# A change to a kernel

A Trainium2 kernel in raw Bass. Each change is traced through the code before it is run; then its result is given, and at the end why.

## The inputs

From the reference program:

~~~python
D_MODEL = 1024
BATCH = 1
SEQ = 512
DEPTH = 2
CHUNK = 64
N_MIXERS = 4
RMS_EPS = 1e-6
A_HEADS = 16
A_HEAD_DIM = D_MODEL // A_HEADS
A_WIDTH = A_HEADS * A_HEAD_DIM
A_LEFT_CHUNKS = 8
A_BAND = (A_LEFT_CHUNKS + 1) * CHUNK
A_MAX_REL = 256
A_REL_SIZE = (CHUNK - 1) + A_MAX_REL + 1
SG_FF = 6 * D_MODEL
SG_HALF = SG_FF // 2
SG_GROUPS = 8
SG_WINDOW = 128
GLA_HEADS = 4
GLA_KEY_WIDTH = D_MODEL // 2
GLA_VALUE_WIDTH = D_MODEL
GLA_DK = GLA_KEY_WIDTH // GLA_HEADS
GLA_DV = GLA_VALUE_WIDTH // GLA_HEADS
GLA_GATE_RANK = 16
GLA_TAU = 16.0
GLA_IN_WIDTH = 2 * GLA_KEY_WIDTH + 2 * GLA_VALUE_WIDTH + GLA_GATE_RANK
SB_HEADS = 16
SB_HEAD_DIM = D_MODEL // SB_HEADS
SB_WIDTH = SB_HEADS * SB_HEAD_DIM
SB_BLOCK = 128
FFN_HIDDEN = 4 * D_MODEL
DEPTH_2 = 1
ATTN_WIDTH = 512
N_HEADS = 8
HEAD_DIM = 64
N_KV_GROUPS = 2
HEADS_PER_GROUP = N_HEADS // N_KV_GROUPS
KV_WIDTH = N_KV_GROUPS * HEAD_DIM
CMP_LEN = 32
CMP_STRIDE = 16
CMP_HIDDEN = 256
SEL_BLOCK = 64
SEL_TOPN = 16
def setup_inputs(seed=0):
    out = dict(first_inputs(seed))
    for name, value in second_inputs(seed + 1).items():
        if name != "x":
            out[name + "_2"] = value
    return out
def setup_inputs(seed=0):
    import zlib
    import numpy as np
    out = dict(_drawn_inputs(seed))
    spreads = {}
    factors = {'norm_mix': 3.529,
     'a_q_gain': 8.0,
     'a_k_gain': 8.0,
     'a_rel_bias': 3.118,
     'b_v_gain': 6.637,
     'b_b_s': 5.618,
     'b_ada_2': 8.0,
     'norm_g_2': 8.0,
     'q_norm_g_2': 8.0,
     'k_cmp_norm_g_2': 21.679,
     'k_slc_norm_g_2': 8.0,
     'k_win_norm_g_2': 8.0,
     'cmp_pos_k_2': 8.0,
     'cmp_pos_v_2': 8.0,
     'cmp_w1_k_2': 6.278,
     'cmp_w2_k_2': 6.613,
     'ssm_a_re_2': 64.0,
     'ssm_a_im_2': 64.0,
     'ssm_log_dt_2': 64.0,
     'ssm_b_re_2': 64.0,
     'ssm_b_im_2': 64.0,
     'ssm_c_re_2': 64.0,
     'ssm_c_im_2': 64.0,
     'glu_w_2': 3.521,
     'glu_b_2': 200.0}
    for name, (base, spread) in spreads.items():
        noise = np.random.default_rng([zlib.crc32(name.encode()), seed]).standard_normal(out[name].shape)
        drawn = base * np.exp(spread * noise) if base else spread * noise
        out[name] = __import__('jax').numpy.asarray(drawn.astype(out[name].dtype))
    for name, factor in factors.items():
        out[name] = (out[name] * factor).astype(out[name].dtype)
    return out
~~~

## The kernel

This version passes the check below. Parts that the changes do not touch are left out, as marked.

~~~python
import concourse.bass as bass
from concourse import mybir
from concourse.alu_op_type import AluOpType as ALU
from contextlib import ExitStack
import math
F32 = mybir.dt.float32
F32R = mybir.dt.float32r
ACT = mybir.ActivationFunctionType
AX = mybir.AxisListType
P = 128
T = 512
D = 1024
KT = D // P
TT = T // P
HT = T // 2
SLAB = 2048
BIG = 1e30
EPS = 1e-6
N_QKV = 12
N_AOUT = 4
N_FFN = 32
N_BV = 12
N_BUO = 24
QUARTERS = 4
CHUNKS = 3
S_QKV = 0
S_AOUT = S_QKV + N_QKV
S_FFN0 = S_AOUT + N_AOUT
S_BV = S_FFN0 + N_FFN
S_BUO = S_BV + N_BV
S_FFN1 = S_BUO + N_BUO
S_HQ = S_FFN1 + N_FFN
S_HKV = S_HQ + 2
S_HCR = S_HKV + 2
S_HCK = S_HCR + 2
S_HCV = S_HCK + 3
S_HU = S_HCV + 4
S_HGLU = S_HU + 2
S_HOUT = S_HGLU + 1
N_SLABS = S_HOUT + 4
ADA_TILES = 48
ADA2_TILES = 24
N_ADA = 2 * ADA_TILES + ADA2_TILES
ADA_FIRST = 12
ADA_QKV = 16
A_HEADS, HD = 16, 64
SG_HALF, SG_GROUPS = 3072, 8
H_HEADS, H_GROUPS, N_BR = 8, 2, 3
CMP_N, CMP_PAD = 31, 32
G_ALL, CH, ST, L = 32, 16, 64, 8
NCH = T // L
GB = 8
NBLK = G_ALL // GB
TAPS = L + 1
ZPAD = (L - 1) * CH
S5_IN = 3 * GB + 4 * GB * CH + 2
TAB = dict(Hc=GB * TAPS * CH, Hs=GB * TAPS * CH, Gt=GB * 2 * P, Er=GB * NCH, Ei=GB * NCH, r8=GB)
TAB_W = sum(TAB.values())
def program(nc, I, out, tab_d, tz_d):
    ctx = ExitStack()
    with ctx:
        sems = {}
        def sem(name):
            if name not in sems:
                sems[name] = ctx.enter_context(nc.semaphore(name))
            return sems[name]
        def sb(name, shape, dt=F32):
            return ctx.enter_context(nc.sbuf_tensor(name, shape, dt))
        ARENA = nc.sbuf_base + 31 & ~31
        placed = [0]
        def at(name, offset, shape, dt=F32):
            size = 4 * math.prod(shape[1:])
            assert ARENA + offset + size <= nc.sbuf_usable_end, (name, offset, size)
            return nc.alloc_sbuf_tensor_at(name, shape, dt, offset=ARENA + offset)
        def seq(name, shape, dt=F32):
            o = placed[0]
            placed[0] += 4 * math.prod(shape[1:]) + 31 & ~31
            return at(name, o, shape, dt)
        K = 1024
# ... lines 80 to 107 left out
        acc = at("acc", 38 * K, [P, T])
        sq_x = at("sq_x", 40 * K, [P, 2, T])
        PRE_AT = 16 * K, 48 * K, 48 * K, 101 * K, 70 * K
# ... lines 111 to 181 left out
        PAR = ["xr", "th", "kk", "r1", "sn", "cs", "h2", "nr", "d2", "fr", "fs", "t1", "t2", "t3", "er", "ei"]
# ... lines 183 to 197 left out
        def parts(tile, sizes):
            o, cut = 0, {}
            for name, n in sizes.items():
                cut[name] = tile[:, o:o + n]
                o += n
            return cut
        def tables(tile):
            cut = parts(tile, TAB)
            return {name: v if name == "r8" else v.rearrange("p (g n) -> p g n", g=GB) for name, v in cut.items()}
# ... lines 207 to 211 left out
        U = at("U", 125 * K, [NCH, G_ALL, L * CH])
        UT = at("UT", 80 * K, [P, G_ALL, NCH])
# ... lines 214 to 226 left out
        ps = [ctx.enter_context(nc.psum_tensor(f"ps{b}", [P, 512], F32)) for b in range(8)]
        block = ctx.enter_context(nc.Block())
        class Count:
            def __init__(self):
                self.at, self.turn, self.reg = {}, {}, None
            def __call__(self, name, more=0):
                n = self.at.get(name, 0) + more
                return n if self.reg is None or not self.turn.get(name) else self.reg * self.turn[name] + n
            def add(self, name, n=1):
                self.at[name] = self.at.get(name, 0) + n
                return self(name)
            def base(self, name):
                return self.at.get(name, 0)
            def loop(self, eng, turns, turn):
                self.turn, before = turn, dict(self.at)
                with eng.Fori(0, turns) as reg:
                    self.reg = reg
                    yield reg
                for name, n in self.at.items():
                    assert n - before.get(name, 0) == turn.get(name, 0), (name, n - before.get(name, 0), turn.get(name, 0))
                    self.at[name] = before.get(name, 0) + turns * turn.get(name, 0)
                self.reg, self.turn = None, {}
        def ps_of(c):
            return ps[c.base("bank") % 8]
        def wait(eng, name, value):
            if not isinstance(value, int) or value > 0:
                eng.wait_ge(sem(name), value)
        A_WALK = [("p", 0), ("p", 1), ("x", 0), ("p", 2), ("x", 1), ("p", 3), ("x", 2), ("v", 0), ("x", 3)]
        UNITS_A = [(h, it) for h in range(A_HEADS) for it in range(TT)]
        UNITS_H = [(i, g, it, br) for i in range(4) for g in range(H_GROUPS) for it in range(TT) for br in range(N_BR)]
        NUA, NUH = len(UNITS_A), len(UNITS_H)
        class Side:
            def __init__(self, per, uses):
                self.per, self.uses, self.steps = per, uses, -(-KT // per) + 1
            def tiles(self, s):
                u, r = divmod(s, self.steps)
                return (u, range(r * self.per, min(KT, (r + 1) * self.per))) if u < 2 * self.uses else (0, ())
            def copy(self, s):
                u, r = divmod(s, self.steps)
                return u if r == self.steps - 1 and u < 2 * self.uses else None
            def slab(self, s):
                return s % (self.uses * self.steps) == 0 and s < 2 * self.uses * self.steps
        SIDE_A, SIDE_H = Side(3, TT), Side(2, 2)
        U_STEP, U_USES = 22, 12
        def u_use(s):
            v, r = divmod(s - U_STEP, 3)
            return v if r == 0 and 0 <= v < U_USES else None
        @block.sync
        def _(sp):
            q = ADA_FIRST // 4
            for i in range(4):
                sp.dma_start(ada_first[:, q * i:q * (i + 1), :], I["ada"][q * i:q * (i + 1)].rearrange("k p d -> p k d"))\
                  .then_inc(sem(f"first_in{i}"), 16)
                if i == 1:
                    for name, tile in (("xT", xT), ("ident", ident), ("norm_g", norm_g), ("mod_b", mod_b), ("aqk_g", aqk_g),
                                       ("bv_g", bv_g)):
                        sp.dma_start(tile[:], I[name]).then_inc(sem("consts_in"), 16)
            for s in range(2):
                sp.dma_start(w_raw[:, s, :], I["slabs"][s]).then_inc(sem(f"raw_in{s}"), 16)
            with sp.Fori(1, N_SLABS // 2) as i:
                for s in range(2):
                    sp.wait_ge(sem("lo_done"), i * 2 + (s - 1))
                    sp.dma_start(w_raw[:, s, :], I["slabs"][i * 2 + s]).then_inc(sem(f"raw_in{s}"), 16)
            for m in range(KT):
                sp.wait_ge(sem("x_final"), m + 1)
                sp.dma_start(out[:, m, :], xT[:, m, :]).then_inc(sem("stored"), 16)
            sp.wait_ge(sem("stored"), 16 * KT)
        @block.gpsimd
        def _(gp):
            for s in range(2):
                gp.dma_start(cond[:, s, :], I["c"][s:s + 1, :].to_broadcast([P, D])).then_inc(sem("c_in"), 16)
            gp.memset(ones[:], 1.0).then_inc(sem("ones_set"), 1)
            gp.memset(eps[:], EPS).then_inc(sem("ones_set"), 1)
            def ada(k0, k1):
                for k in range(k0, k1):
                    if k >= ADA_FIRST + 2:
                        gp.wait_ge(sem("ada_used"), k - 1)
                    gp.dma_start(ada_raw[:, k % 2, :], I["ada"][k]).then_inc(sem(f"ada_in{k % 2}"), 16)
            ada(ADA_FIRST, 16 + ADA_QKV)
            gp.wait_ge(sem("acc_free"), 4 + 4 * len(A_WALK))
            for h in range(A_HEADS + 2):
                if h < A_HEADS:
                    if h >= 3:
                        gp.wait_ge(sem("s_done"), TT * (h - 2))
                    gp.dma_start(a_bias[:, h % 3, :], I["a_bias"][h]).then_inc(sem(f"bias_in{h % 3}"), 16)
                if h >= 2:
                    ada(16 + ADA_QKV + h - 2, 16 + ADA_QKV + h - 1)
            with gp.Fori(0, ADA_TILES // 2) as i:
                for s in range(2):
                    gp.wait_ge(sem("ada_used"), i * 2 + (ADA_TILES + s - 1))
                    gp.dma_start(ada_raw[:, s, :], I["ada"][i * 2 + (ADA_TILES + s)]).then_inc(sem(f"ada_in{s}"), 16)
            gp.wait_ge(sem("slab_used"), S_BV)
            gp.dma_start(b_ws[:], I["b_ws"]).then_inc(sem("bws_in"), 16)
            gp.dma_start(b_bs[:], I["b_bs"][0:1].to_broadcast([P, SG_GROUPS, P])).then_inc(sem("bws_in"), 16)
            gp.wait_ge(sem("slab_used"), S_FFN1)
            tiles = ADA2_TILES // QUARTERS
            with gp.Fori(0, NBLK) as blk:
                gp.dma_start(s5_in[:], I["s5_in"][blk]).then_inc(sem("s5_in"), 16)
                gp.dma_start(dsk[:], I["dsk"][blk]).then_inc(sem("s5_in"), 16)
                for j in range(tiles):
                    gp.wait_ge(sem("ada_used"), blk * tiles + (2 * ADA_TILES + j - 1))
                    gp.dma_start(ada_raw[:, j % 2, :], I["ada"][blk * tiles + (2 * ADA_TILES + j)]).then_inc(sem(f"ada_in{j % 2}"), 16)
                gp.wait_ge(sem("ktp_done"), blk + 1)
                for j in range(L):
                    gp.dma_start(tz_d[blk][CH * j:CH * (j + 1)], KTp[:, :, ZPAD - CH * j:ZPAD - CH * j + L * CH])\
                      .then_inc(sem("s5_stored"), 16)
                gp.wait_ge(sem("tab_done"), blk + 1)
                gp.dma_start(tab_d[blk], s5_tab[:]).then_inc(sem("s5_stored"), 16)
            gp.wait_ge(sem("ada_used"), N_ADA)
            gp.wait_ge(sem("s5_stored"), 16 * (L + 1) * NBLK)
            small = [("h_cmask", h_cmask), ("h_flag", h_flag), ("cos", cos), ("sin", sin), ("qg_b", qg_b), ("kg_b", kg_b),
                     ("wg", wg), ("posT", posT), ("w2c", w2c), ("kcg_b", kcg_b), ("h_mask", h_mask), ("glu_b", glu_b)]
            for name, tile in small:
                gp.dma_start(tile[:], I[name]).then_inc(sem("h_in"), 16)
            for b in range(NBLK):
                if b == 0:
                    gp.wait_ge(sem("side_free"), 2 * (SIDE_A.uses + SIDE_H.uses) + U_USES)
                elif b == 1:
                    gp.wait_ge(sem("ho_done"), NUH)
                else:
                    gp.wait_ge(sem("y_mm"), 2 * (b - 1))
                gp.dma_start(s5_t[b % 2][:], tab_d[b]).then_inc(sem(f"tab_in{b % 2}"), 16)
                gp.dma_start(Tz[b % 2][:], tz_d[b]).then_inc(sem(f"tab_in{b % 2}"), 16)
        @block.tensor
        def _(pe):
            c = Count()
            mm = nc.tensor.matmul
            def bank(full=False):
                wait(pe, "acc_free", c("bank", -7))
                b = ps_of(c)
                c.add("bank")
                return b
            def three(o, w, x, start, stop, weights_move=False):
                for n, (a, b) in enumerate(((0, 0), (0, 1), (1, 0))):
                    l, r = (x[a], w[b]) if weights_move else (w[a], x[b])
                    last = mm(o, l, r, start=start and n == 0, stop=stop and n == 2)
                return last
            def slab_t(x, nk=KT, tiles=2, ready=None, first=True, final=True, after=None, banks=None, n=T):
                s = c.base("slab") % 2
                wait(pe, "lo_done", c("slab", 1))
                for m in range(tiles):
                    b = banks[m] if banks else bank()
                    for k in range(nk):
                        if ready and m == 0:
                            pe.wait_ge(sem(ready[0]), c(ready[1], k + 1))
                        cols = slice((k * tiles + m) * P, (k * tiles + m + 1) * P)
                        last = three(b[:, 0:n], (w_hi[s][:, cols], w_lo[s][:, cols]), (x[0](k), x[1](k)),
                                     first and k == 0, final and k == nk - 1)
# ... lines 375 to 380 left out
            def tile_of(hi, lo):
                return (lambda k: hi[:, k, :]), (lambda k: lo[:, k, :])
            H = tile_of(h_hi, h_lo)
            def panel_natural():
                bs = [bank() for _ in range(TT)]
                for half in range(2):
                    s = c.base("slab") % 2
                    wait(pe, "lo_done", c("slab", 1))
                    for t in range(TT):
                        ts = slice(t * P, (t + 1) * P)
                        for kk in range(4):
                            k, cols = 4 * half + kk, slice(kk * 512, (kk + 1) * 512)
                            last = three(bs[t][:], (w_hi[s][:, cols], w_lo[s][:, cols]), (h_hi[:, k, ts], h_lo[:, k, ts]),
                                         k == 0, k == KT - 1, weights_move=True)
                        if t == TT - 1:
                            last.then_inc(sem("slab_used"), 1)
# ... lines 397 to 400 left out
            def reserve(half):
                norm_banks[half] = c.base("bank") + 1, bank(), bank()
            def sums(half):
                n = c.base("tails") - 1
                pe.wait_ge(sem("nsq"), 12 * n + 8 + 4 * half)
                pe.wait_ge(sem("nacc"), 9 * n + 6 + 3 * half)
                b = norm_banks[half][1]
                for t in range(2):
                    ts = slice(HT * half + t * P, HT * half + (t + 1) * P)
                    mm(b[:, t:t + 1], acc[:, ts], ones[:, 0:1], start=True, stop=False)
                    last = mm(b[:, t:t + 1], sq7[:, ts], ones[:, 0:1], start=False, stop=True)
                last.then_inc(sem("nsum"), 1)
            def spread(half):
                n, _, b = norm_banks[half]
                pe.wait_ge(sem("acc_free"), n)
                for t in range(2):
                    j = 2 * half + t
                    last = mm(b[:, t * P:(t + 1) * P], rstd[:, j:j + 1].to_broadcast([P, P]), ident[:], start=True, stop=True)
                last.then_inc(sem("nbc"), 1)
                c.add("halves")
            h_seen = [0]
            def h_ready(half, k):
                n = KT * (c.base("norms") * 2 + half) + k + 1
                if h_seen[0] < n:
                    pe.wait_ge(sem("nlo"), n)
                    h_seen[0] = n
            def half_tiles(x, half, ready, beside):
                for j in range(2):
                    s = (c.base("slab") + j) % 2
                    wait(pe, "lo_done", c("slab", 1 + j))
                    for m in range(2):
                        b = bank()
                        for k in range(KT):
                            ready(k)
                            cols, ts = slice((k * 2 + m) * P, (k * 2 + m + 1) * P), slice(HT * half, HT * half + HT)
                            last = three(b[:, 0:HT], (w_hi[s][:, cols], w_lo[s][:, cols]), (x[0](k)[:, ts], x[1](k)[:, ts]),
                                         k == 0, k == KT - 1)
# ... lines 438 to 447 left out
                def beside(j, m, k):
                    if (j, m, k) == (0, 0, 4):
                        sums(0)
                    if (j, m, k) == (0, 1, 2):
                        spread(0)
# ... lines 453 to 455 left out
            def head():
                def beside(j, m, k):
                    if (j, m, k) == (0, 0, KT - 1):
                        sums(1)
                    if (j, m, k) == (0, 1, 5):
                        spread(1)
                reserve(1)
                half_tiles(H, 0, lambda k: h_ready(0, k), beside)
                half_tiles(H, 1, lambda k: h_ready(1, k), lambda j, m, k: None)
                c.add("norms")
            def head_natural(beside=True):
                if beside:
                    reserve(1)
                for half in range(2):
                    bs = [bank(), bank()]
                    for j in range(2):
                        s = (c.base("slab") + j) % 2
                        wait(pe, "lo_done", c("slab", 1 + j))
                        for t in range(2):
                            ts = slice(HT * half + t * P, HT * half + (t + 1) * P)
# ... lines 476 to 488 left out
            def transposes(src, signal, parts=P):
                b, col = bank(), 0
                for a in src:
                    w = a.shape[0]
                    last = nc.tensor.transpose(b[0:a.shape[-1], col:col + w], a, ident[0:w, 0:w])
                    col += w
                last.then_inc(sem(signal), 1)
            def attention(units, score, value, pre, extra=lambda s: None):
                U = len(units)
                for s in range(U + 4):
                    if s < U:
                        if s >= 3:
                            pe.wait_ge(sem(pre + "s_done"), s - 2)
                        q, k, n = score(units[s])
                        mm(ps[s % 3][:, 0:n], q, k, start=True, stop=True).then_inc(sem(pre + "s_full"), 1)
                    u = s - 3
                    if 0 <= u < U:
# ... lines 506 to 527 left out
            def side(plan, s, pair):
                u, ks = plan.tiles(s)
                sl = c.base("slab") % 2
                if plan.slab(s):
                    wait(pe, "lo_done", c("slab", 1))
                for k in ks:
                    if k == 0:
                        wait(pe, "side_free", base[0])
                        base[0] += 1
                    o, w, x, move = pair(u, k, sl)
# ... lines 538 to 595 left out
            def score_a(u):
                h, it = u
                r = slice(HD * (h % 2), HD * (h % 2) + HD)
                return a_qT[r, h // 2, it * P:(it + 1) * P], a_kT[r, h // 2, 0:P * (it + 1)], P * (it + 1)
            def value_a(u, j):
                if u == (8, 0):
                    pe.wait_ge(sem("side_free"), 2 * TT)
                return a_v[:, j, u[0] * HD:(u[0] + 1) * HD]
            def pair_a(u, k, sl):
                t, cols = u % TT, slice(k * 256, (k + 1) * 256)
                return (ps[7][:, 0:256], (w_hi[sl][:, cols], w_lo[sl][:, cols]),
                        (h_hi[:, k, t * P:(t + 1) * P], h_lo[:, k, t * P:(t + 1) * P]), True)
# ... lines 608 to 620 left out
                    def mix(m):
                        gm = KT * ch + 2 * s + m
                        if gm == 0:
                            pe.wait_ge(sem("bv_scaled"), TT)
                        b = bank()
                        for t in range(TT):
                            last = mm(b[:, t * P:(t + 1) * P], b_v[:, t, gm * P:(gm + 1) * P], b_ws[:, gm // 3, :], start=True, stop=True)
                        last.then_inc(sem("mix_full"), 1)
# ... lines 629 to 674 left out
            def score_h(u):
                i, g, it, br = u
                r, ts = slice(HD * g, HD * g + HD), slice(it * P, (it + 1) * P)
                if br == 0:
                    return hq[r, i, ts], kcT[r, :], CMP_PAD
                return hqr[r, i, ts], hk[r, br - 1, 0:P * (it + 1)], P * (it + 1)
            def value_h(u, j):
                i, g, it, br = u
                return vc[:, g, :] if br == 0 else hv[:, j, (br - 1) * P + g * HD:(br - 1) * P + (g + 1) * HD]
            def pair_h(u, k, sl):
                cols = slice((2 * k + u % 2) * P, (2 * k + u % 2 + 1) * P)
                return ps[7][:], (w_hi[sl][:, cols], w_lo[sl][:, cols]), (h_hi[:, k, :], h_lo[:, k, :]), False
# ... lines 687 to 708 left out
            def states(blk):
                t = tables(s5_t[blk % 2])
                pe.wait_ge(sem(f"tab_in{blk % 2}"), 32 * (blk // 2 + 1))
                for q in range(2):
                    b = bank()
                    for g in range(GB):
                        last = mm(b[:, g * NCH:(g + 1) * NCH], t["Gt"][:, g, q * P:(q + 1) * P], UT[:, blk * GB + g, :], start=True, stop=True)
                    last.then_inc(sem("x_full"), 1)
# ... lines 717 to 741 left out
        def _(act):
            c = Count()
            A = nc.scalar.activation
            def split():
                n = c.base("split")
                if c.reg is None and n >= N_SLABS:
                    return
                s = n % 2
                act.wait_ge(sem(f"raw_in{s}"), (c("split", -s) if c.reg is None else c("split", -s)) * 8 + 16)
                wait(act, "slab_used", c("split", -1))
                A(w_hi[s][:], w_raw[:, s, :], ACT.Copy).then_inc(sem("hi_done"), 1)
                c.add("split")
            def full(m, tiles=2):
                if m == tiles - 1:
                    act.wait_ge(sem("slab_used"), c("slab", 1))
                else:
                    act.wait_ge(sem("acc_full"), c.add("full"))
                b = ps_of(c)
                c.add("bank")
                return b
            def skip_t(tiles=2):
                split()
                c.add("full", tiles - 1)
                c.add("bank", tiles)
                c.add("slab")
            def natural(use):
                split()
                c.add("slab")
                natural_end(use)
            def natural_end(use):
                split()
                for t in range(TT):
                    use(t, full(t, TT)) if use else (c.add("bank"), c.add("full", t < TT - 1))
                c.add("slab")
            def head_natural(use):
                head()
                c.add("slab")
                for t in range(2):
                    use(t, full(t, TT))
                split()
                for t in range(2, TT):
                    use(t, full(t, TT))
                c.add("slab")
            def square(o, half):
                act.wait_ge(sem("acc_free"), c("bank"))
                i = o if half is None else o + 3 * half
                ts = slice(0, T) if half is None else slice(HT * half, HT * half + HT)
                if o == 0:
                    to = acc[:]
                elif o == KT - 1:
                    to = sq7[:, ts]
                else:
                    wait(act, "nacc", 9 * (c.base("tails") - 1) + i - 2)
                    to = sq_x[:, i % 2, 0:T if half is None else HT]
                A(to, xT[:, o, ts], ACT.Square).then_inc(sem("nsq"), 1)
            def tail(stage=None):
                c.add("tails")
# ... lines 799 to 820 left out
            def root(half):
                b = ps_of(c)
                c.add("bank", 2)
                if c.base("tails"):
                    act.wait_ge(sem("nsum"), 2 * c.base("tails") - 1 + half)
                else:
                    act.wait_ge(sem("nsum0"), KT)
                A(stat[:, 2 * half:2 * half + 2], b[:, 0:2], ACT.Sqrt, bias=eps[:], scale=1.0 / D).then_inc(sem("nstd"), 1)
            SHIFT = 0, 24, 48, 72, 96
            def high_norm(half, work=None):
                i = c.base("tails")
                n, ts = 2 * i + half, slice(HT * half, HT * half + HT)
                for k in range(KT):
                    if k < KT - 1:
                        act.wait_ge(sem("npre"), (KT - 1) * n + k + 1)
                    else:
                        act.wait_ge(sem("acc_free"), c("bank"))
                    A(h_hi[:, k, ts], pre[i][:, k % 4, :], ACT.Identity, bias=mod[:, SHIFT[i] + k:SHIFT[i] + k + 1]).then_inc(sem("nhi"), 1)
                    if work and k == 3:
                        work()
            def head():
                split()
                root(1)
                high_norm(1)
            def side(plan, s, place):
                if plan.slab(s):
                    split()
                u = plan.copy(s)
                if u is not None:
                    if u % plan.uses == plan.uses - 1:
                        c.add("slab")
                        act.wait_ge(sem("slab_used"), c("slab"))
                    else:
                        act.wait_ge(sem("acc_full"), c.add("full"))
                    o = place(u)
                    A(o, ps[7][:, 0:o.shape[-1]], ACT.Copy).then_inc(sem("side_free"), 1)
            def u_copy(v):
                act.wait_ge(sem("u_full"), v + 1)
                if v < 8:
                    o = U[:, 8 * (v // 2):8 * (v // 2) + 8, 64 * (v % 2):64 * (v % 2) + 64].rearrange("n g (j c) -> n j g c", c=CH)
                    A(o, ps[7][0:NCH, :].rearrange("n (j g c) -> n j g c", j=4, g=8), ACT.Copy).then_inc(sem("side_free"), 1)
                else:
                    A(UT[:, 8 * (v - 8):8 * (v - 8) + 8, :], ps[7][:].rearrange("p (g n) -> p g n", n=NCH), ACT.Copy).then_inc(sem("side_free"), 1)
# ... lines 864 to 887 left out
            def s5_stage(s):
# ... lines 889 to 891 left out
                elif s == 1:
                    act.wait_ge(sem("ang_done"), c("blk", 1))
                    wait(act, "s5_stored", c("blk") * (16 * (L + 1)))
                    A(par["r1"][:], par["xr"][:], ACT.Exp).then_inc(sem("trig_done"), 1)
                    A(tab["r8"], par["xr"][:], ACT.Exp, scale=float(L)).then_inc(sem("trig_done"), 1)
# ... lines 897 to 909 left out
            def ffn(stage=None):
                turn = dict(slab=8, split=8, bank=24 if stage else 16, full=8, blk=1 if stage else 0)
                for part in range(3):
                    for _ in (c.loop(act, QUARTERS - 2, turn) if part == 1 else range(1)):
                        if part == 0:
                            head()
                            for g in range(8):
# ... lines 917 to 921 left out
                                b = full(1 if g in (5, 7) else 0)
                                A(relu[:, g % 2, 0:HT], b[:, 0:HT], ACT.Relu).then_inc(sem("relu_done"), 1)
                                if g:
                                    high_half(g - 1, 1)
# ... lines 926 to 949 left out
            def high_half(g, behind):
                ts = slice(HT * (g // 4), HT * (g // 4) + HT)
                act.wait_ge(sem("acc_free"), c("bank", -behind))
                A(hid_hi[:, g % 4, ts], relu2[:, g % 2, 0:HT], ACT.Copy).then_inc(sem("hid_hi_done"), 1)
            def high(g, behind):
                act.wait_ge(sem("acc_free"), c("bank", -behind))
                A(hid_hi[:, g, :], relu2[:, g % 2, :], ACT.Copy).then_inc(sem("hid_hi_done"), 1)
# ... lines 957 to 961 left out
            for k in range(KT):
                if k >= 2:
                    act.wait_ge(sem("nsum0"), k - 1)
                A(sq_x[:, k % 2, :], xT[:, k, :], ACT.Square).then_inc(sem("nsq0"), 1)
            split()
            root(0)
# ... lines 968 to 970 left out
            for kind, p in A_WALK:
                if kind == "p":
                    def square_a(t, b):
                        wait(act, "a_red", p)
                        A(a_sq[:, t, :], b[:], ACT.Square).then_inc(sem("a_sq_done"), 1)
                    natural(square_a)
# ... lines 977 to 995 left out
            for ch in range(CHUNKS):
                for s in range(4):
                    split()
                    for m in range(2):
                        b = full(m)
                        wait(act, "acc_free", c("bank", -1))
                        A(b_u[:], b[:], ACT.Gelu).then_inc(sem("bu_done"), 1)
                        c.add("bank")
# ... lines 1004 to 1012 left out
            def square_q(t, b):
                A(h_sq[:, t, :], b[:], ACT.Square).then_inc(sem("h_sq_done"), 1)
            act.wait_ge(sem("s5_stored"), 16 * (L + 1) * NBLK)
            head_natural(square_q)
            act.wait_ge(sem("h_red"), 1)
# ... lines 1018 to 1021 left out
            def square_k(t, b):
                A(h_t1[:, t, :, :], b[:, 0:256].rearrange("p (a b) -> p a b", b=32), ACT.Square).then_inc(sem("h_sq_done"), 1)
# ... lines 1024 to 1050 left out
            for i in range(4):
                act.wait_ge(sem("hxo_gated"), i + 1)
                A(o_hi[:, i, :], h_gate[:, i % 2, :], ACT.Copy).then_inc(sem("hxo_hi"), 1)
                c.add("bank")
            for blk in range(NBLK):
                c.add("bank", 2)
                for q in range(2):
# ... lines 1058 to 1077 left out
        def _(dve):
            c = Count()
            V = nc.vector
            tt, ts_, stt, cp = V.tensor_tensor, V.tensor_scalar, V.scalar_tensor_tensor, V.tensor_copy
            def step(ins, *more):
                for i in (ins, *more):
                    i.then_inc(sem("dve_step"), 1)
                    c.add("step")
                dve.wait_ge(sem("dve_step"), c("step"))
            def split():
                n = c.base("split")
                if c.reg is None and n >= N_SLABS:
                    return
                s = n % 2
                dve.wait_ge(sem("hi_done"), c("split", 1))
                tt(w_lo[s][:], w_raw[:, s, :], w_hi[s][:].bitcast(F32), ALU.subtract).then_inc(sem("lo_done"), 1)
                c.add("split")
            def full(m, tiles=2):
                if m == tiles - 1:
                    dve.wait_ge(sem("slab_used"), c("slab", 1))
                else:
                    dve.wait_ge(sem("acc_full"), c.add("full"))
                b = ps_of(c)
                c.add("bank")
                return b
            def free(ins, n=1):
                ins.then_inc(sem("acc_free"), n)
            def freed():
                dve.wait_ge(sem("acc_free"), c("bank"))
            def ada(n, which):
                for _ in range(n):
                    o, s = c.base("ada") - ada_base[0], c.base("ada") % 2
                    first = c.reg is None and c.base("ada") < ADA_FIRST
                    if first:
                        dve.wait_ge(sem(f"first_in{c.base('ada') * 4 // ADA_FIRST}"), 16)
                    else:
                        dve.wait_ge(sem(f"ada_in{s}"), c("ada", -s - ADA_FIRST) * 8 + 16)
                    w = ada_first[:, c.base("ada"), :] if first else ada_raw[:, s, :]
                    V.tensor_tensor_reduce(out=w, in0=w, in1=cond[:, which, :], scale=1.0, scalar=0.0, op0=ALU.mult, op1=ALU.add,
                                           accum_out=mod_s[:, o:o + 1]).then_inc(sem("ada_used"), 1)
                    c.add("ada")
            ada_base = [0]
            def ada_put():
                n, first = c.base("ada") - ada_base[0], c("ada", ada_base[0] - c.base("ada"))
                dve.wait_ge(sem("ada_used"), c("ada"))
                tt(mod[:, bass.ds(first, n)], mod_s[:, 0:n], mod_b[:, bass.ds(first, n)], ALU.add).then_inc(sem("mod_done"), 1)
                c.add("mod")
                dve.wait_ge(sem("mod_done"), c("mod"))
                ada_base[0] = c.base("ada")
            def residual(g, extra=lambda s: None):
                for s in range(4):
                    split()
                    extra(s)
                    for m in range(2):
                        o = 2 * s + m
                        b = full(m)
                        free(stt(xT[:, o, :], b[:], mod[:, g + o:g + o + 1], xT[:, o, :], ALU.mult, ALU.add))
                    c.add("slab")
            def add_square(o, half=None):
                n, i = c.base("tails") - 1, o + 3 * (half or 0)
                ts = slice(0, T) if half is None else slice(HT * half, HT * half + HT)
                dve.wait_ge(sem("nsq"), 12 * n + 1 + o + 4 * (half or 0))
                wait(dve, "nacc", 9 * n + i - 1)
                tt(acc[:, ts], acc[:, ts], sq_x[:, i % 2, 0:T if half is None else HT], ALU.add).then_inc(sem("nacc"), 1)
            def residual_half(g, o, half):
                b = full(o % 2 if half else 0)
                ts = slice(HT * half, HT * half + HT)
                free(stt(xT[:, o, ts], b[:, 0:HT], mod[:, g + o:g + o + 1], xT[:, o, ts], ALU.mult, ALU.add))
                if half and o % 2:
                    c.add("slab")
            def tail(g, extra=lambda s: None):
                c.add("tails")
                for s in range(2):
                    split()
                    extra(s)
                    for m in range(2):
                        o = 2 * s + m
                        b = full(m)
                        free(stt(xT[:, o, :], b[:], mod[:, g + o:g + o + 1], xT[:, o, :], ALU.mult, ALU.add))
                        if o >= 2:
                            add_square(o - 1)
                    c.add("slab")
                split()
                extra(2)
                for o in range(4, KT):
                    residual_half(g, o, 0)
                    add_square(o - 1, 0 if o > 4 else None)
                    if o == 4:
                        extra(3)
                    if o == 5:
                        scales()
                invert(0)
                apply(0, split)
                for o in range(4, KT):
                    residual_half(g, o, 1)
                    if o > 4:
                        add_square(o - 1, 1)
            SHIFT = 0, 24, 48, 72, 96
            def scales():
                i = c.base("tails")
                step(stt(mod_a[:], mod[:, SHIFT[i] + 8:SHIFT[i] + 16], 1.0, norm_g[:, i, :], ALU.add, ALU.mult))
            def invert(half):
                r = slice(2 * half, 2 * half + 2)
                dve.wait_ge(sem("nstd"), 2 * c.base("tails") + half + 1)
                free(V.reciprocal(rstd[:, r], stat[:, r]))
                c.add("bank")
            def apply(half, work=None):
                i = c.base("tails")
                n, ts, sh = 2 * i + half, slice(HT * half, HT * half + HT), SHIFT[i]
                dve.wait_ge(sem("nbc"), n + 1)
                b = ps_of(c)
                c.add("bank")
                for k in range(KT + 2):
                    if k < KT:
                        if k >= 4:
                            dve.wait_ge(sem("nlo"), KT * n + k - 3)
                        ins = stt(pre[i][:, k % 4, :], xT[:, k, ts], mod_a[:, k:k + 1], b[:, 0:HT], ALU.mult, ALU.mult)
                        if k < KT - 1:
                            ins.then_inc(sem("npre"), 1)
                        else:
                            free(ins)
                    if k >= 2:
                        o = k - 2
                        dve.wait_ge(sem("nhi"), KT * n + o + 1)
                        stt(h_lo[:, o, ts], pre[i][:, o % 4, :], mod[:, sh + o:sh + o + 1], h_hi[:, o, ts].bitcast(F32), ALU.add, ALU.subtract)\
                            .then_inc(sem("nlo"), 1)
                    if work and k == 5:
                        work()
            def head():
                split()
                invert(1)
                apply(1)
            def natural(use, tiles=0):
                split()
                c.add("slab")
                ada(tiles, 0)
                natural_end(use)
            def natural_end(use):
                split()
                for t in range(TT):
                    use(t, full(t, TT))
                c.add("slab")
            def head_natural(use):
                head()
                c.add("slab")
                for t in range(2):
                    use(t, full(t, TT))
                split()
                for t in range(2, TT):
                    use(t, full(t, TT))
                c.add("slab")
            def attention(units, width, mask, combine, pre, plan):
                U = len(units)
                S = a_s if pre == "" else h_s
# ... lines 1232 to 1248 left out
            def ffn(g, tiles, which, stage=None):
                turn = dict(slab=8, split=8, bank=24 if stage else 16, full=8, hid=KT, ada=tiles, mod=1, blk=1 if stage else 0)
                share = [(tiles * (s + 1)) // 8 - tiles * s // 8 for s in range(8)]
                steps = c.base("step")
                for part in range(3):
                    if part == 1:
                        turn["step"] = c.base("step") - steps
                    ada_base[0] = c.base("ada")
                    for _ in (c.loop(dve, QUARTERS - 2, turn) if part == 1 else range(1)):
                        quarter(g, share, which, part == 0, part == 2, stage)
            def quarter(g, share, which, first, last, stage):
                def beside(s):
                    if stage:
                        stage(s)
                    ada(share[s], which)
                def behind(s):
                    beside(4 + s)
                    if s == 3:
                        ada_put()
# ... lines 1268 to 1310 left out
            def low_half(o):
                ts = slice(HT * (o // 4), HT * (o // 4) + HT)
                dve.wait_ge(sem("hid_hi_done"), c("hid", o + 1))
                tt(hid_lo[:, o % 4, ts], relu2[:, o % 2, 0:HT], hid_hi[:, o % 4, ts].bitcast(F32), ALU.subtract)\
                    .then_inc(sem("hid_lo_done"), 1)
            def low(o):
                dve.wait_ge(sem("hid_hi_done"), c("hid", o + 1))
                tt(hid_lo[:, o, :], relu2[:, o % 2, :], hid_hi[:, o, :].bitcast(F32), ALU.subtract).then_inc(sem("hid_lo_done"), 1)
            p_ = {k: v[:] for k, v in par.items()}
            p_.update((k, s5_i[k]) for k in ("ar", "ai", "dt"))
            def m_(o, a, b, op=ALU.mult):
                return tt(p_[o], p_[a], p_[b], op)
            def over(a, n):
                return a.unsqueeze(2).to_broadcast([P, GB, n])
            def taps(a, n):
                return a.unsqueeze(2).to_broadcast([P, GB, n, CH])
            def power(a, n):
                return a[:, 0:n, :].rearrange("p n g -> p g n").unsqueeze(3).to_broadcast([P, GB, n, CH])
            def four(z, n):
                return z[:, :, 0:n * CH].rearrange("p g (n c) -> p g n c", c=CH)
            def angles():
                MAGIC, C1 = 12582912.0, 6.28125
                C2 = 2 * math.pi - C1
                PI_DOWN = 3.1415925
                dve.wait_ge(sem("dt_done"), c("blk", 1))
                step(m_("xr", "ar", "dt"), m_("th", "ai", "dt"))
                step(ts_(p_["kk"], p_["th"], 1 / (2 * math.pi), MAGIC, ALU.mult, ALU.add))
                step(ts_(p_["kk"], p_["kk"], MAGIC, None, ALU.subtract))
                step(stt(p_["t1"], p_["kk"], -C1, p_["th"], ALU.mult, ALU.add))
                step(stt(p_["th"], p_["kk"], -C2, p_["t1"], ALU.mult, ALU.add))
                ts_(p_["th"], p_["th"], PI_DOWN, -PI_DOWN, ALU.min, ALU.max).then_inc(sem("ang_done"), 1)
# ... lines 1342 to 1375 left out
            def h_cos():
                wait(dve, "s5_stored", c("blk") * (16 * (L + 1)))
                step(tt(four(t_a, TAPS), taps(s5_i["Co"], TAPS), power(Lr1, TAPS), ALU.mult))
                dve.wait_ge(sem("gt_done"), c("blk") * 4 + 4)
                free(tt(four(t_b, TAPS), taps(s5_i["Cx"], TAPS), power(Ls1, TAPS), ALU.mult), 4)
                c.add("bank", 4)
                freed()
                tt(tab["Hc"], t_a[:], t_b[:], ALU.add).then_inc(sem("hc_done"), 1)
                dve.wait_ge(sem("hc_done"), c("blk", 1))
# ... lines 1385 to 1417 left out
            def s5_stage(s):
                if s in S5_STAGES:
                    S5_STAGES[s]()
# ... lines 1421 to 1453 left out
            def mask_a(u):
                h, it = u
                if it == 0:
                    dve.wait_ge(sem(f"bias_in{h % 3}"), 16 * (h // 3 + 1))
                return a_bias[:, h % 3, P * (TT - 1 - it):T]
            def combine_a(u, unit):
                h, it = unit
                dve.wait_ge(sem("o_full"), u + 1)
                ts_(a_o[:, it, h * HD:(h + 1) * HD], ps[5 + u % 2][:, 0:HD], row_inv[:, u % 8:u % 8 + 1], None, ALU.mult).then_inc(sem("o_done"), 1)
                if it == 1:
                    ada(1, 0)
                if it == TT - 1 and h % 8 == 7:
                    ada_put()
# ... lines 1467 to 1480 left out
                def sq(t, b):
                    dve.wait_ge(sem("bv_done"), TT * p + t + 1)
                    v = b_v[:, t, p * 512:(p + 1) * 512]
                    free(V.tensor_tensor_reduce(out=b[:], in0=v, in1=v, scale=1.0, scalar=0.0, op0=ALU.mult, op1=ALU.add,
                                                accum_out=vss[:, t, p:p + 1]))
# ... lines 1486 to 1513 left out
            N_SMALL = 12
# ... lines 1515 to 1529 left out
            def rope(src, dst, heads, signal):
                x = src[:].rearrange("p t (h d) -> p t h d", d=HD)
                o = dst[:].rearrange("p t (h d) -> p t h d", d=HD)
                x1, x2, o1, o2 = x[:, :, :, 0:32], x[:, :, :, 32:HD], o[:, :, :, 0:32], o[:, :, :, 32:HD]
                co = cos[:].unsqueeze(2).to_broadcast([P, TT, heads, 32])
                si = sin[:].unsqueeze(2).to_broadcast([P, TT, heads, 32])
                a, b = h_t1[:, :, 0:heads, :], h_t2[:, :, 0:heads, :]
                step(tt(a, x1, co, ALU.mult), tt(b, x2, si, ALU.mult))
                step(tt(o1, a, b, ALU.subtract))
                step(tt(a, x2, co, ALU.mult), tt(b, x1, si, ALU.mult))
                tt(o2, a, b, ALU.add).then_inc(sem(signal), 1)
                dve.wait_ge(sem(signal), 1)
# ... lines 1542 to 1564 left out
            def half(tile, k):
                split()
                for m in range(2):
                    b = full(m)
                    free(cp(tile[:, 2 * k + m, :], b[:]))
                c.add("slab")
            def blocks(kind):
                ins = []
                src = crT[:, kind, :].rearrange("p (n l) -> p l n", l=16)
                for lp in range(2):
                    for g in range(H_GROUPS):
                        r = slice(HD * g, HD * g + HD)
                        for half_ in range(2):
                            ins.append(tt(bl[HD * lp:HD * lp + HD, 8 * half_:8 * half_ + 8, CMP_PAD * g:CMP_PAD * g + CMP_N],
                                          src[r, :, half_:half_ + CMP_N].rearrange("p (a b) n -> p a b n", b=2)[:, :, lp, :],
                                          posT[r, kind, 16 * half_:16 * half_ + 16].rearrange("p (a b) -> p a b", b=2)[:, :, lp].unsqueeze(2)
                                          .to_broadcast([HD, 8, CMP_N]), ALU.add))
                step(*ins)
            def split_blocks(kind):
                step(cp(bl_hi[:], bl[:]))
                tt(bl_lo[:], bl[:], bl_hi[:].bitcast(F32), ALU.subtract).then_inc(sem("bl_done"), 1)
                dve.wait_ge(sem("bl_done"), kind + 1)
# ... lines 1587 to 1637 left out
            def mask_h(u):
                i, g, it, br = u
                return h_cmask[:, it, :] if br == 0 else h_mask[:, P * (TT - 1 - it):T]
# ... lines 1641 to 1670 left out
            def y_free(blk):
                dve.wait_ge(sem("yn_gelu"), 2 * blk + 2)
                free(V.engine_nop(), 2)
                c.add("bank", 2)
# ... lines 1675 to 1726 left out
def kernel(**inputs):
# ... lines 1728 to 1732 left out
    def natural(w):
        K, N = w.shape
        return w.reshape(K // 512, 4, 128, N // 512, 512).transpose(3, 0, 2, 1, 4).reshape(-1, 128, SLAB)
    def transposed(w):
        K, N = w.shape
        return w.reshape(8, 128, N // 256, 256).transpose(2, 1, 0, 3).reshape(-1, 128, SLAB)
    def down(w, parts):
        return [transposed(x) for x in np.split(w, parts, axis=0)]
    def ffn(l):
        up = np.split(transposed(a["ffn_w1"][l]), QUARTERS)
        return [x for pair in zip(up, down(a["ffn_w2"][l], QUARTERS)) for x in pair]
# ... lines 1744 to 1763 left out
    ada = lambda m: m.T.reshape(-1, 128, D)
    A = {"slabs": slabs, "ada": np.concatenate([ada(a["ada_w"][0]), ada(a["ada_w"][1]), ada(a["w_ada_2"][0])]),
# ... lines 1766 to 1769 left out
         "aqk_g": np.stack([np.tile(a["a_q_gain"][0], 2), np.tile(a["a_k_gain"][0], 2)], 1),
# ... lines 1771 to 1792 left out
    A["posT"] = np.tile(np.stack([a["cmp_pos_k_2"][0].T, a["cmp_pos_v_2"][0].T], 1), (2, 1, 1))
    A["w2c"] = np.stack([a[f"cmp_w2_{x}_2"][0].reshape(2, 128, 64).transpose(1, 0, 2) for x in "kv"], 1)
    A["glu_b"] = col(a["glu_b_2"][0])
    half = np.repeat([-1.0, 1.0], 64)
# ... lines 1797 to 1799 left out
    A["s5_in"] = np.concatenate(
        [per_block(np.tile(a["ssm_a_re_2"][0].T, (2, 1))), per_block(np.tile(a["ssm_a_im_2"][0].T, (2, 1))),
# ... lines 1802 to 1809 left out
    for name, v in A.items():
        v = f(v)
        arrays[f"in_{name}"] = v
        I[name] = nc.dram_tensor(f"in_{name}", v.shape, F32, kind="ExternalInput").ap()
    out = nc.dram_tensor("out_x", (128, KT, T), F32, kind="ExternalOutput").ap()
    tab_d = nc.dram_tensor("s5_tables", (NBLK, 128, TAB_W), F32, kind="Internal").ap()
    tz_d = nc.dram_tensor("s5_toeplitz", (NBLK, 128, GB, L * CH), F32, kind="Internal").ap()
# ... lines 1817 to 1821 left out
~~~

## The check

Each version is built for the chip and then run in the instruction-level simulator with its race detector on. The run must end, and the outputs must be finite and agree with the reference within bounds. A version can fail by a data race, a semaphore race, a deadlock, NaN or inf, wrong values, a read of memory that it has not written, or a refusal by the build. The simulator fills memory that was never written with NaN and refuses most reads of bytes that still belong to an earlier tile.

## Change 1, to the kernel above

~~~diff
--- before.py
+++ after.py
@@ -293,6 +293,21 @@
             sp.wait_ge(sem("stored"), 16 * KT)
         @block.gpsimd
         def _(gp):
+            def add_square(norm, o, half=None):
+                i = o + 3 * (half or 0)
+                ts = slice(0, T) if half is None else slice(HT * half, HT * half + HT)
+                gp.wait_ge(sem("nsq"), 12 * (norm - 1) + 1 + o + 4 * (half or 0))
+                if 9 * (norm - 1) + i > 1:
+                    gp.wait_ge(sem("nacc"), 9 * (norm - 1) + i - 1)
+                gp.tensor_tensor(acc[:, ts], acc[:, ts], sq_x[:, i % 2, 0:T if half is None else HT], ALU.add).then_inc(sem("nacc"), 1)
+            def add_halves(norm):
+                for half in range(2):
+                    for o in range(4, KT - 1):
+                        add_square(norm, o, half)
+            def add_squares(norm):
+                for o in range(1, 4):
+                    add_square(norm, o)
+                add_halves(norm)
             for s in range(2):
                 gp.dma_start(cond[:, s, :], I["c"][s:s + 1, :].to_broadcast([P, D])).then_inc(sem("c_in"), 16)
             gp.memset(ones[:], 1.0).then_inc(sem("ones_set"), 1)
@@ -311,27 +326,43 @@
                     gp.dma_start(a_bias[:, h % 3, :], I["a_bias"][h]).then_inc(sem(f"bias_in{h % 3}"), 16)
                 if h >= 2:
                     ada(16 + ADA_QKV + h - 2, 16 + ADA_QKV + h - 1)
-            with gp.Fori(0, ADA_TILES // 2) as i:
+            add_squares(1)
+            with gp.Fori(0, ADA_TILES // 2 - 1) as i:
                 for s in range(2):
                     gp.wait_ge(sem("ada_used"), i * 2 + (ADA_TILES + s - 1))
                     gp.dma_start(ada_raw[:, s, :], I["ada"][i * 2 + (ADA_TILES + s)]).then_inc(sem(f"ada_in{s}"), 16)
+            ada(2 * ADA_TILES - 2, 2 * ADA_TILES - 1)
+            for o in range(1, 4):
+                add_square(2, o)
+            ada(2 * ADA_TILES - 1, 2 * ADA_TILES)
+            add_halves(2)
             gp.wait_ge(sem("slab_used"), S_BV)
             gp.dma_start(b_ws[:], I["b_ws"]).then_inc(sem("bws_in"), 16)
             gp.dma_start(b_bs[:], I["b_bs"][0:1].to_broadcast([P, SG_GROUPS, P])).then_inc(sem("bws_in"), 16)
+            add_squares(3)
             gp.wait_ge(sem("slab_used"), S_FFN1)
             tiles = ADA2_TILES // QUARTERS
-            with gp.Fori(0, NBLK) as blk:
+            def s5_block(blk, last=False):
                 gp.dma_start(s5_in[:], I["s5_in"][blk]).then_inc(sem("s5_in"), 16)
                 gp.dma_start(dsk[:], I["dsk"][blk]).then_inc(sem("s5_in"), 16)
                 for j in range(tiles):
                     gp.wait_ge(sem("ada_used"), blk * tiles + (2 * ADA_TILES + j - 1))
                     gp.dma_start(ada_raw[:, j % 2, :], I["ada"][blk * tiles + (2 * ADA_TILES + j)]).then_inc(sem(f"ada_in{j % 2}"), 16)
+                if last:
+                    add_square(4, 1)
                 gp.wait_ge(sem("ktp_done"), blk + 1)
                 for j in range(L):
                     gp.dma_start(tz_d[blk][CH * j:CH * (j + 1)], KTp[:, :, ZPAD - CH * j:ZPAD - CH * j + L * CH])\
                       .then_inc(sem("s5_stored"), 16)
+                if last:
+                    add_square(4, 2)
+                    add_square(4, 3)
                 gp.wait_ge(sem("tab_done"), blk + 1)
                 gp.dma_start(tab_d[blk], s5_tab[:]).then_inc(sem("s5_stored"), 16)
+            with gp.Fori(0, NBLK - 1) as blk:
+                s5_block(blk)
+            s5_block(NBLK - 1, True)
+            add_halves(4)
             gp.wait_ge(sem("ada_used"), N_ADA)
             gp.wait_ge(sem("s5_stored"), 16 * (L + 1) * NBLK)
             small = [("h_cmask", h_cmask), ("h_flag", h_flag), ("cos", cos), ("sin", sin), ("qg_b", qg_b), ("kg_b", kg_b),
@@ -1133,12 +1164,6 @@
                         b = full(m)
                         free(stt(xT[:, o, :], b[:], mod[:, g + o:g + o + 1], xT[:, o, :], ALU.mult, ALU.add))
                     c.add("slab")
-            def add_square(o, half=None):
-                n, i = c.base("tails") - 1, o + 3 * (half or 0)
-                ts = slice(0, T) if half is None else slice(HT * half, HT * half + HT)
-                dve.wait_ge(sem("nsq"), 12 * n + 1 + o + 4 * (half or 0))
-                wait(dve, "nacc", 9 * n + i - 1)
-                tt(acc[:, ts], acc[:, ts], sq_x[:, i % 2, 0:T if half is None else HT], ALU.add).then_inc(sem("nacc"), 1)
             def residual_half(g, o, half):
                 b = full(o % 2 if half else 0)
                 ts = slice(HT * half, HT * half + HT)
@@ -1154,14 +1179,11 @@
                         o = 2 * s + m
                         b = full(m)
                         free(stt(xT[:, o, :], b[:], mod[:, g + o:g + o + 1], xT[:, o, :], ALU.mult, ALU.add))
-                        if o >= 2:
-                            add_square(o - 1)
                     c.add("slab")
                 split()
                 extra(2)
                 for o in range(4, KT):
                     residual_half(g, o, 0)
-                    add_square(o - 1, 0 if o > 4 else None)
                     if o == 4:
                         extra(3)
                     if o == 5:
@@ -1170,8 +1192,6 @@
                 apply(0, split)
                 for o in range(4, KT):
                     residual_half(g, o, 1)
-                    if o > 4:
-                        add_square(o - 1, 1)
             SHIFT = 0, 24, 48, 72, 96
             def scales():
                 i = c.base("tails")
~~~

### Trace

1. Hunks in order.
 - Hunk 1: Pool gains `add_square`, `add_halves`, `add_squares`. They touch `acc`, `sq_x`, and semaphores `nsq` and `nacc`.
 - Hunk 2a: `add_squares(1)` follows the attention bias loop. The ada `Fori` shrinks from 24 to 23 turns, and tiles 94 and 95 are issued around the adds of norm 2.
 - Hunk 2b: `add_squares(3)` follows the `b_ws`/`b_bs` DMAs.
 - Hunk 2c: the S5 loop runs 3 turns and then one unrolled block. Adds of norm 4 sit between its `ada_used`, `ktp_done` and `tab_done` waits, and `add_halves(4)` follows.
 - Hunks 3 to 5: DVE loses `add_square` and its three call sites in `tail`.

2. Count of adds per norm. Pool issues o=1,2,3 full width, then o=4,5,6 for half 0, then o=4,5,6 for half 1. So i = 1..9 in order and `nacc` rises 9 per norm. The removed code issued o-1 = 1,2 in the slab loop, 3 at o==4, 4,5,6 in half 0 and 4,5,6 in half 1. This is the same list. PE waits `9 * n + 6 + 3 * half`, so half 0 wants 6 and half 1 wants 9; both match.

3. Thresholds. DVE's `n = c.base("tails") - 1` becomes `norm - 1`. ACT makes 12 squares per norm: o=0..3, then 4..7 for half 0, then 4..7 for half 1. For norm 1, add o=1 waits `nsq` 2, add o=6 half 0 waits 7, and add o=6 half 1 waits 11. The half-1 squares of o=4..6 are numbers 9, 10, 11, so each add waits its own square. In norm 4, i=1 waits `nsq` 38 and `nacc` 27. The guard `if 9 * (norm - 1) + i > 1` skips only the wait for 0.

4. Are the bytes guarded on Pool? Each add waits the preceding `nacc`, so the read of `acc` follows completion of the last Pool write. The Trainium skill's GPSIMD page warns that consecutive Pool instructions are no barrier between cores; here each wait is present, and each lane stays on its own partition. `sq_x` slot i%2 is refilled by ACT only after `wait(act, "nacc", 9 * (c.base("tails") - 1) + i - 2)`. For i=3 that is the add of i=1, the same slot.

5. At a norm boundary i=9 and the next i=1 both use slot 1, while ACT waits only 9n-1. Can ACT overwrite what Pool still reads? `sums(1)` on PE waits `nacc` 9(n), then `nsum` rises, and ACT's `root(1)` waits `2 * tails - 1 + half` before any later square. That closes the slot, and it closes `acc` for the next o=0 as well.

6. DVE lost waits on `nsq` and `nacc`. Does DVE still follow the adds before the region is reused? `invert(1)` waits `nstd`, which follows `root(1)`, `nsum` and PE's `nacc` wait. Before it, `head` runs only `split`, which writes `w_lo`. In `tail`, DVE writes `xT`, `mod_a`, `rstd`, `pre` and `h_lo`, and `w_lo` in `split`. Half-0 and half-1 columns of `xT` are disjoint, so the squares of one half do not meet residual writes of the other. Earlier squares of whole tiles 0..3 are not rewritten in the tail.

7. Operands. `gp.tensor_tensor` reads two F32 SBUF tiles and writes F32 SBUF: `acc` [128, 512 or 256] and `sq_x` of the same width. No PSUM operand appears, which is what the skill forbids for Pool. The argument order is the one DVE's `tt` used.

8. Pool is in order, so a DMA placed after an add can be late. Norm 1: the preceding loop ends with ada tile 47, waiting `ada_used` 46. `combine_a` consumes one tile per head, 16 in all, bringing the count to 48 before the output projection. Tiles 48 onward are wanted by the first ffn, after norm 1. The adds need only ACT's squares and DVE residuals. No cycle.

9. Norm 2, the tightest interleaving. With 12 tiles per quarter, the shares are 1,2,1,2,1,2,1,2. The last quarter holds 84..95, so the tail takes 90 in `extra(0)`, 91 and 92 in `extra(1)`, 93 in `extra(2)`, and 94 and 95 in `extra(3)`.
 - `Fori` turns i=0, 11 and 22 load 48/49, 70/71 and 92/93; tile 93 waits `ada_used` 92, reached by tile 91.
 - Tile 94 waits 93, met by tile 92 inside `extra(1)`.
 - Adds 1..3 need `nsq` 14..16, that is residuals 0..3, all issued by DVE before `extra(2)`.
 - Tile 95 waits 94, met by tile 93 in `extra(2)`. DVE wants 95 only in `extra(3)`, after `residual_half(4,0)`.
 - The halves follow and need residuals after that. PE's `sums(0)` stands in the later work of the half loop (`half_tiles`, partly left out).
 No cycle. Slot parity is kept: 94%2=0 and 95%2=1.

10. Norm 3: `b_ws` and `b_bs` are issued before the adds, so the B mixer's inputs are not held up. The S5 DMAs waited `slab_used` S_FFN1 already, which comes after the last slab of that tail. Their targets were not ordered behind all of the adds before either, when DVE made them.

11. Norm 4. With 6 tiles the shares are 0,1,1,1,0,1,1,1. Block 3 holds 114..119. j=5 waits `ada_used` 118, met by tile 117 in `extra(1)`. Then add 1 needs `nsq` 38: residuals 0 and 1, earlier on DVE. ACT's `square(2)` waits `nacc` 27, already there; `square(3)` waits 28, add 1. No cycle so far.

12. Next come `ktp_done` 4, adds 2 and 3, and `tab_done` 4. ACT's half-0 `square(4)` waits `nacc` 29, add 2, and so `ktp_done`; `square(6)` waits 31, the first half add, and so `tab_done`. Could ACT stand at `square(4)` while the stage that yields `ktp_done` needs ACT? The stage schedule, ACT's `tail` and `s5_stage` are left out, so this stays unproved either way. DVE's `extra(3)` precedes `residual_half(5,0)`, so a `tab_done` by stage 7 precedes what `square(6)` wants. The printed `s5_stored` waits ask only for earlier blocks, `c("blk") * 144`.

13. Unrolled block: with `blk` = 3 the indices are plain ints, 3*6+96+j, `ktp_done` 4 and `tab_d[3]`. The total of `s5_stored` stays 16*9*4. The later `small` DMAs wait `ada_used` 120 as before.

14. Weighing. Counts, slots and operands agree, and the lost DVE waits are covered through `nsum` and `nstd`. The riskiest new access is Pool's read-modify-write of `acc` on a queue that also carries DMA waits. The `nsq`/`nacc` waits close its memory side, and the ada count of step 9 closes its progress for norm 2. The remaining risk is a deadlock in norm 4 around `ktp_done`, which the printed lines do not show. The forecast is a pass.

Verdict before the run: it passes the check (chance of passing: 80 in 100).

### Result

The version passed the check. It also gave the right result on a Trainium2 chip.

## Why change 1 passed

A near version deadlocked:

~~~text
DeadlockException: Deadlock detected!
simulate(): machine quiescent with 15 timeline(s) still parked — deadlock:
  Core 0: DVE waits for ACT, ACT waits for PL, PL waits for DVE.
  The program has branches, so an instruction said to be still to come may never run.
  Core 0: DVE is stuck at I-14423 (TensorTensor, kernel.py:1120): hi_done (Sem185) is 47 and must be >= 48. ACT I-11383 (Act
~~~

From that version to this one:

~~~diff
--- before.py
+++ after.py
@@ -328,9 +328,13 @@
                     ada(16 + ADA_QKV + h - 2, 16 + ADA_QKV + h - 1)
             add_squares(1)
-            with gp.Fori(0, ADA_TILES // 2) as i:
+            with gp.Fori(0, ADA_TILES // 2 - 1) as i:
                 for s in range(2):
                     gp.wait_ge(sem("ada_used"), i * 2 + (ADA_TILES + s - 1))
                     gp.dma_start(ada_raw[:, s, :], I["ada"][i * 2 + (ADA_TILES + s)]).then_inc(sem(f"ada_in{s}"), 16)
-            add_squares(2)
+            ada(2 * ADA_TILES - 2, 2 * ADA_TILES - 1)
+            for o in range(1, 4):
+                add_square(2, o)
+            ada(2 * ADA_TILES - 1, 2 * ADA_TILES)
+            add_halves(2)
             gp.wait_ge(sem("slab_used"), S_BV)
             gp.dma_start(b_ws[:], I["b_ws"]).then_inc(sem("bws_in"), 16)
~~~

The version holds because Pool makes adds 1 to 3 of norm 2 before it waits for `ada_used` 94. The place is the split `ada(2 * ADA_TILES - 2, 2 * ADA_TILES - 1)`, the three `add_square(2, o)`, then `ada(2 * ADA_TILES - 1, 2 * ADA_TILES)`.

In the near version the `Fori` ran 24 turns, and its last DMA, tile 95, waited for `ada_used` 94 before `add_squares(2)`. DVE makes that count with tile 93, in `extra(2)`, behind the `split()` of the tail's third slab. That slab is number 46; splits run one slab ahead, so this `split()` wants `hi_done` 48, the message's number. ACT stood at 47, waiting for Pool: likely at `wait(act, "nacc", 9 * (c.base("tails") - 1) + i - 2)`, which is 10 for o=3 and needs add 1. ACT's `tail` is left out and the message shown does not name Pool's wait.

In this version tile 94 needs only 93, reached by tile 92 in `extra(1)`. Add 1 then runs, ACT gets past the square and the split, and DVE reaches tile 93. The deciding rule comes from the code: Pool's stream is one sequence, so an add behind a wait cannot release the engine that must satisfy it.

The trace in hindsight. The forecast was right. Step 9 decided it: its shares 1,2,1,2,1,2,1,2, tile 94 on 93 in `extra(1)` and tile 95 on 94 in `extra(2)` recount correctly, and the latter is the wait that blocks the near version. It did not spell out the `hi_done` link between DVE and ACT.

One sentence of step 12 is false as written: the printed `s5_stored` waits do not all ask only for earlier blocks. ACT before `head_natural(square_q)` and Pool before the `small` DMAs wait for all four, `16 * (L + 1) * NBLK`; only the waits with `c("blk")` ask for earlier ones. Step 6's list of DVE's writes in `tail` also leaves out those made through `extra`: `ada_raw`, `mod_s` and `mod`, and those of the S5 stages. Neither changes the forecast.

Step 12 left open whether ACT at `square(4)` (`nacc` 29) blocks the stage behind `ktp_done`; it rested on the left-out `s5_stage` and ACT's `tail`. The passing run settles that no deadlock arises there. Step 9 also touched `half_tiles`, partly left out; the run bears out its finding. The chip's right result stands beside the simulator's pass.

To carry over. When work that another engine waits for moves onto a queue that also issues DMAs behind waits, count for each wait ahead of it which instruction meets that wait, and check that this instruction does not itself stand behind the moved work.
